# A change to a kernel

A Trainium2 kernel in Tile. Each change is traced through the code before it is run; then its result is given, and at the end why.

## The inputs

From the reference program:

~~~python
D_MODEL = 1024
BATCH = 1
SEQ = 1024
DEPTH = 2
GRID_W = 64
CTX_LEN = 256
BR_W = 512
D_A = BR_W
N_A = 64
H_A = D_A // N_A
R_DECAY = 64
R_ICLR = 64
GN_EPS = 64e-5
D_B = BR_W
CONV_K = 3
H_C = 4
DH_C = 64
DV_C = 2 * DH_C
D_QC = H_C * 2 * DH_C
D_C = H_C * DV_C
Q_BLOCK = 128
ROPE_BASE = 10000.0
N_BRANCH = 3
RMS_EPS = 1e-6
IN_WIDTHS = (D_A, D_A, D_A, R_DECAY, R_DECAY, R_ICLR, R_ICLR, D_A,
             D_B, D_B, D_B, D_B,
             D_QC, D_QC, D_C, D_C,
             N_BRANCH * D_MODEL)
N_IN = 4 * D_A + 2 * R_DECAY + 2 * R_ICLR + 4 * D_B + 2 * D_QC + 2 * D_C + N_BRANCH * D_MODEL
kernel_name = "hybrid_rwkv7_shortconv_diffattn_prefix_dit"
_drawn_inputs = setup_inputs
def setup_inputs(seed: int = 0) -> dict:
    key = jax.random.key(seed)
    ks = jax.random.split(key, 26)
    L, D = DEPTH, D_MODEL
    def nrm(k, shape, scale):
        return jax.random.normal(k, shape, jnp.float32) * scale
    return {
        "x": nrm(ks[0], (BATCH, SEQ, D), 1.0),
        "c": nrm(ks[1], (BATCH, D), 1.0),
        "ctx": nrm(ks[2], (BATCH, CTX_LEN, D), 1.0),
        "c_ctx": nrm(ks[3], (D,), 1.0),
        "w_mod": nrm(ks[4], (L, D, 3 * D), 0.5 * D ** -0.5),
        "b_mod": nrm(ks[5], (L, 3 * D), 0.02),
        "norm_g": 1.0 + nrm(ks[6], (L, D), 0.02),
        "w_in": nrm(ks[7], (L, D, N_IN), D ** -0.5),
        "decay_w0": jax.random.uniform(ks[8], (L, 2, D_A), jnp.float32, -5.0, 1.0),
        "decay_up": nrm(ks[9], (L, 2, R_DECAY, D_A), 0.1 * R_DECAY ** -0.5),
        "iclr_a0": nrm(ks[10], (L, 2, D_A), 0.5),
        "iclr_up": nrm(ks[11], (L, 2, R_ICLR, D_A), 0.1 * R_ICLR ** -0.5),
        "k_k": 0.85 + nrm(ks[12], (L, D_A), 0.05),
        "k_a": 1.0 + nrm(ks[13], (L, D_A), 0.05),
        "r_k": nrm(ks[14], (L, H_A, N_A), 0.1),
        "gn_g": 1.0 + nrm(ks[15], (L, D_A), 0.02),
        "gn_b": nrm(ks[16], (L, D_A), 0.02),
        "conv_w": nrm(ks[17], (L, CONV_K, D_B), CONV_K ** -0.5),
        "conv_b": nrm(ks[18], (L, D_B), 0.02),
        "qk_norm_g": 1.0 + nrm(ks[19], (L, 2, DH_C), 0.02),
        "lambda_qk": nrm(ks[20], (L, 4, DH_C), 0.1),
        "subln_g": 1.0 + nrm(ks[21], (L, DV_C), 0.02),
        "w_branch": nrm(ks[22], (L, N_BRANCH, BR_W, D), BR_W ** -0.5),
        "w_out": nrm(ks[23], (L, D, D), D ** -0.5),
    }
def setup_inputs(seed=0):
    import zlib
    import numpy as np
    out = dict(_drawn_inputs(seed))
    spreads = {}
    factors = {'norm_g': 4.55,
     'decay_up': 52.409,
     'iclr_up': 7.914,
     'k_k': 59.08,
     'k_a': 37.131,
     'gn_g': 64.0,
     'gn_b': 64.0,
     'conv_b': 43.564,
     'qk_norm_g': 26.201,
     'lambda_qk': 8.0,
     'subln_g': 64.0,
     'iclr_a0': 3.448}
    for name, (base, spread) in spreads.items():
        noise = np.random.default_rng([zlib.crc32(name.encode()), seed]).standard_normal(out[name].shape)
        drawn = base * np.exp(spread * noise) if base else spread * noise
        out[name] = __import__('jax').numpy.asarray(drawn.astype(out[name].dtype))
    for name, factor in factors.items():
        out[name] = (out[name] * factor).astype(out[name].dtype)
    return out
~~~

## The kernel

This version passes the check below. Parts that the changes do not touch are left out, as marked.

~~~python
import math
from contextlib import ExitStack
import concourse.bass as bass
import concourse.tile as tile
from concourse import mybir
from concourse._compat import with_exitstack
F32 = mybir.dt.float32
F32R = mybir.dt.float32r
I32 = mybir.dt.int32
AF = mybir.ActivationFunctionType
ALU = mybir.AluOpType
AX = mybir.AxisListType
PSUM = bass.MemoryType.PSUM
DRAM = bass.MemoryType.DRAM
NL = 2
T = 1280
TL = 1024
GROUPS = {True: [(0, 512), (512, 512), (1024, 256)], False: [(0, 512), (512, 512)]}
KAPPA = math.exp(-0.5)
FTH = 1
B_LW, B_KR, B_V, B_QD, B_KD, B_VD, B_UC, B_GZ, B_ZA, B_ZC, B_G = 0, 1, 5, 7, 9, 11, 13, 17, 21, 23, 25
V_W0, V_A0, V_KK, V_KA, V_RK, V_GG, V_GB, V_CW, V_CB, V_NG, V_BM, V_SG, NV = (
    0, 8, 16, 20, 24, 28, 32, 36, 48, 52, 60, 84, 85)
C_ID, C_BO, C_CM, C_MASK, C_ONE, C_SELB, C_SEL, C_E, C_J, NCONST = (
    0, 128, 256, 384, 512, 544, 672, 674, 930, 1058)
@with_exitstack
def tile_backbone(ctx: ExitStack, tc: tile.TileContext, xT_in, cond_in, w_mod, vecs, w_in, d_up, a_up,
                  qkg, lqk, w_br, w_out, consts, rope, out):
    nc = tc.nc
    te, ve, se, gp, dma = nc.tensor, nc.vector, nc.scalar, nc.gpsimd, nc.sync
    def pool(name, bufs=1, space=None, es=ctx):
        kw = {} if space is None else {"space": space}
        return es.enter_context(tc.tile_pool(name=name, bufs=bufs, **kw))
    const = pool("const")
# ... lines 35 to 40 left out
    def pj_tile():
        pjn[0] += 1
        return pjs[pjn[0] // 2 % len(pjs)].tile([128, 512], F32, tag="pj", name="pjt")
    cst = const.tile([128, NCONST], F32, name="cst")
# ... lines 45 to 51 left out
    jrev = cst[:, C_J:C_J + 128]
    sel2 = cst[:, C_SEL:C_SEL + 2]
    eye4 = cst[:, C_E:C_E + 256].rearrange("p (i m) -> p i m", m=8)
    eps = const.tile([128, 4], F32, name="eps")
    for i, v in enumerate((1e-6, 1e-12, 64e-5, 0.5)):
        ve.memset(eps[:, i:i + 1], v)
    rst = const.tile([128, 8, 64], F32, name="rst")
    ve.memset(rst, 1.0)
    ve.memset(rst[:, :, 0:1], 0.0)
    sc32 = const.tile([128, 8, 32], F32, name="sc32")
    ve.memset(sc32, 0.0)
    def dtile(shape, name):
        return dr.tile(shape, F32, name=name)
# ... lines 65 to 77 left out
    o_dr = [[dtile([128, T], f"o{l}_{h}") for h in range(4)] for l in range(NL)]
    hT = [None]
    def big_pair(nm, groups):
        tiles = {}
        for g, (t0, n) in enumerate(GROUPS[True]):
            if (t0, n) in groups:
                tiles[t0] = [big.tile([128, 8, n], F32R, tag=f"big{x}{g}", name=f"{nm}{x}{g}") for x in "hl"]
        return tiles
    def tok(tiles, k, t0, n):
        base = 0 if t0 < 512 else 512 if t0 < 1024 else 1024
        return tuple(t[:, k, t0 - base:t0 - base + n] for t in tiles[base])
    def split(hi, lo, src):
        se.copy(out=hi, in_=src)
        ve.tensor_tensor(out=lo, in0=src, in1=hi, op=ALU.subtract)
    def wblock(src, nk=8):
        res = []
        for q in range(nk // 4):
            raw = wp.tile([128, 4, 256], F32, tag="wraw", name="wraw", bufs=2)
            dma.dma_start(out=raw, in_=src[:, 4 * q:4 * q + 4, :])
            hi = wp.tile([128, 4, 256], F32R, tag="whi", name="whi", bufs=3)
            lo = wp.tile([128, 4, 256], F32R, tag="wlo", name="wlo", bufs=3)
            split(hi, lo, raw)
            res.append((hi, lo))
        return res
    def mm3(ps, terms):
        n = 3 * len(terms)
        c = 0
        for (sh, sl), (mh, ml) in terms:
            for a, b in ((sh, mh), (sh, ml), (sl, mh)):
                te.matmul(out=ps, lhsT=a, rhs=b, start=(c == 0), stop=(c == n - 1))
                c += 1
    def cm_group(w, j, mov, t0, n):
        ps = pj_tile()
        terms = []
        for k in range(4 * len(w)):
            hi, lo = w[k // 4]
            s = slice(128 * j, 128 * j + 128)
            terms.append(((hi[:, k % 4, s], lo[:, k % 4, s]),
                          tok(mov, k, t0, n) if isinstance(mov, dict) else
                          (mov[0][:, k, t0:t0 + n], mov[1][:, k, t0:t0 + n])))
        mm3(ps[:, :n], terms)
        return ps[:, :n]
    def cm_block(w, j, mov, groups, cb):
        for t0, n in groups:
            cb(cm_group(w, j, mov, t0, n), t0, n)
    def tm_block(w, pairs, cb, late=lambda f: f()):
        for i0 in pairs:
            ps = pj_tile().rearrange("p (e f) -> p e f", e=2)
            for e in range(2):
                t0 = (i0 + e) * 128
                terms = []
                for k in range(8):
                    hi, lo = w[k // 4]
                    terms.append((tok(hT[0], k, t0, 128),
                                  (hi[:, k % 4, :], lo[:, k % 4, :])))
                mm3(ps[:, e, :], terms)
            late(lambda ps=ps, i0=i0: cb(ps, i0))
    def rsqrt_to(o, src, scale, ei, tmp):
        se.activation(out=tmp, in_=src, func=AF.Ln, scale=scale, bias=0.0 if ei is None else eps[:, ei:ei + 1])
        se.activation(out=o, in_=tmp, func=AF.Exp, scale=-0.5)
    def newton(rs, x, scale, tmp):
        ve.tensor_tensor(out=tmp, in0=rs, in1=rs, op=ALU.mult)
        ve.scalar_tensor_tensor(out=tmp, in0=x, scalar=-0.5 * scale, in1=tmp, op0=ALU.mult, op1=ALU.mult)
        ve.scalar_tensor_tensor(out=rs, in0=tmp, scalar=1.5, in1=rs, op0=ALU.add, op1=ALU.mult)
    def rsqrt_small(o, x, tmp):
        ve.tensor_scalar(out=tmp.bitcast(I32), in0=x.bitcast(I32), scalar1=1, scalar2=None, op0=ALU.logical_shift_right)
        ve.tensor_scalar(out=o.bitcast(I32), in0=tmp.bitcast(I32), scalar1=-1.0, scalar2=float(0x5f3759df),
                         op0=ALU.mult, op1=ALU.add)
        for _ in range(3):
            newton(o, x, 1.0, tmp)
    ones_t = const.tile([128, 128], F32, name="ones_t")
    ve.memset(ones_t, 1.0)
    cond = const.tile([128, 8, 2], F32, name="cond")
    cth = const.tile([128, 8, 2], F32, name="cth")
    dma.dma_start(out=cond, in_=cond_in)
    se.activation(out=cth, in_=cond, func=AF.Tanh, scale=0.5)
    ve.tensor_scalar(out=cth, in0=cth, scalar1=0.5, scalar2=0.5, op0=ALU.mult, op1=ALU.add)
    ve.tensor_tensor(out=sc32[:, :, 0:2], in0=cth, in1=cond, op=ALU.mult)
    vec, modT, G, up, hv = [], [], [], [], []
    for l in range(NL):
        vec.append(small.tile([128, NV], F32, name=f"vec{l}"))
        dma.dma_start(out=vec[l], in_=vecs[l])
        modT.append(small.tile([128, 24, 2], F32, name=f"modT{l}"))
        G.append(small.tile([128, 8, 2], F32, name=f"G{l}"))
        hv.append(small.tile([128, NV], F32, name=f"hv{l}"))
        ve.tensor_scalar(out=hv[l], in0=vec[l], scalar1=0.5, scalar2=None, op0=ALU.mult)
    def mod_stage(l, blocks, tags=(("wm", 1),)):
        for x, b in enumerate(blocks):
            ps = pj_tile()
            tag, nb = tags[x % len(tags)]
            raw = wp.tile([128, 8, 128], F32, tag=tag, name="wm", bufs=nb)
            dma.dma_start(out=raw, in_=w_mod[l, b])
            for k in range(8):
                g = k % 4
                te.matmul(out=ps[32 * g:32 * g + 32, 0:128], lhsT=sc32[:, k, :], rhs=raw[:, k, :],
                          start=(k < 4), stop=(k >= 4), skip_group_check=True)
            mr = small.tile([128, 128], F32, tag="mr", name="mr", bufs=2)
            ve.tensor_copy(out=mr, in_=ps[:, 0:128])
            pm = pj_tile()
            te.matmul(out=pm[:, 0:2], lhsT=mr, rhs=sel2, start=True, stop=True)
            m = modT[l][:, b, :]
            ve.tensor_scalar(out=m, in0=pm[:, 0:2], scalar1=vec[l][:, V_BM + b:V_BM + b + 1], scalar2=None, op0=ALU.add)
            if 8 <= b < 16:
                ve.tensor_scalar(out=G[l][:, b - 8, :], in0=m, scalar1=1.0, scalar2=vec[l][:, V_NG + b - 8:V_NG + b - 7],
                                 op0=ALU.add, op1=ALU.mult)
            elif b >= 16:
                ve.tensor_scalar(out=m, in0=m, scalar1=0.5, scalar2=None, op0=ALU.mult)
    def norm_stage(l, xt, groups, sp, pps):
        for t0, n in groups:
            ci = 1 if t0 >= TL else 0
            ps = pps.tile([128, 512], F32, tag="st", name="st")
            for k in range(8):
                sq = sp.tile([128, 512], F32, tag="sq", name="sq", bufs=2)
                se.activation(out=sq[:, :n], in_=xt[k][:, t0:t0 + n], func=AF.Square)
                g = k % 4
                te.matmul(out=ps[32 * g:32 * g + 32, :n], lhsT=one32, rhs=sq[:, :n], start=(k < 4), stop=(k >= 4),
                          skip_group_check=True)
            st = sp.tile([128, 512], F32, tag="sts", name="sts", bufs=1)
            ve.tensor_copy(out=st[:, :n], in_=ps[:, :n])
            ps2 = pps.tile([128, 512], F32, tag="st", name="st")
            te.matmul(out=ps2[:, :n], lhsT=selb, rhs=st[:, :n], start=True, stop=True)
            rs = sp.tile([128, 512], F32, tag="rs", name="rs", bufs=1)
            ve.tensor_scalar(out=st[:, :n], in0=ps2[:, :n], scalar1=1.0 / 1024, scalar2=1e-6, op0=ALU.mult, op1=ALU.add)
            t = sp.tile([128, 512], F32, tag="ht", name="ht", bufs=2)
            rsqrt_to(rs[:, :n], st[:, :n], 1.0, None, t[:, :n])
            newton(rs[:, :n], st[:, :n], 1.0, t[:, :n])
            for k in range(8):
                t = sp.tile([128, 512], F32, tag="ht", name="ht", bufs=2)
                ve.scalar_tensor_tensor(out=t[:, :n], in0=xt[k][:, t0:t0 + n], scalar=G[l][:, k, ci:ci + 1],
                                        in1=rs[:, :n], op0=ALU.mult, op1=ALU.mult)
                sh = modT[l][:, k, ci:ci + 1]
                hi, lo = tok(hT[0], k, t0, n)
                se.activation(out=hi, in_=t[:, :n], func=AF.Identity, bias=sh)
                ve.scalar_tensor_tensor(out=lo, in0=t[:, :n], scalar=sh, in1=hi, op0=ALU.add, op1=ALU.subtract)
    lam = [None]
    dd_all = [None]
    def proj_stage(l, lowp, les):
        full = l < NL - 1
        gall, gq = GROUPS[True], GROUPS[full]
        tall = list(range(0, 10, 2))
        tq = tall if full else list(range(0, 8, 2))
        h_ = hT[0]
        es = ExitStack()
        p1 = pool("p1", es=es)
        ps = pool("p1s", bufs=2, space=PSUM, es=es)
        def t512(tag, bufs=2, n=512, dt=F32):
            return p1.tile([128, n], dt, tag=tag, name=tag, bufs=bufs)
        low = [[lowp.tile([128, T], F32R, tag=f"low{i}{d}", name=f"low{i}{d}") for d in range(2)] for i in range(2)]
        w = wblock(w_in[l, B_LW])
        for t0, n in [gall[y] for y in ((1, 2, 0) if l else (0, 1, 2))]:
            for i in range(2):
                p = cm_group(w, i, h_, t0, n)
                tl = lowp.tile([128, 512], F32, tag="tl", name="tl")
                se.activation(out=tl[:, :n], in_=p, func=AF.Copy if i else AF.Tanh)
                ll = lowp.tile([128, 512], F32R, tag="ll", name="ll")
                for d in range(2):
# ... lines 234 to 238 left out
        oka = p1.tile([128, 4], F32, tag="oka", name="oka")
        ve.tensor_scalar(out=oka, in0=hv[l][:, V_KA:V_KA + 4], scalar1=-1.0, scalar2=1.0, op0=ALU.mult, op1=ALU.add)
        def streams(pr, t0, n, uh, ul, ksb, kk, r):
            nc_ = n // 64
            for d in range(2):
                c0 = (1280 - t0 - n) // 64 if d else (0 if t0 >= TL else 4 + t0 // 64)
                rev = (lambda a: a[:, :n][:, ::-1]) if d else (lambda a: a[:, :n])
                c3 = lambda a: rev(a).rearrange("p (c t) -> p c t", t=64)
                f3 = lambda a: a[:, :n].rearrange("p (c t) -> p c t", t=64)
                tws = []
                for i, o in enumerate((V_W0, V_A0)):
                    pw = ps.tile([128, 512], F32, tag="pw", name="pw")
                    h = slice(64 * d, 64 * d + 64)
                    te.matmul(out=pw[:, :n], lhsT=uh[:, 2 * i + d, :], rhs=low[i][d][:, t0:t0 + n], start=True, stop=False)
                    te.matmul(out=pw[:, :n], lhsT=ul[h, 2 * i + d, :], rhs=low[i][d][h, t0:t0 + n], start=False, stop=True)
                    tw = t512(f"tw{i}", bufs=1)
                    c = o + 4 * d + pr
                    se.activation(out=tw[:, :n], in_=rev(pw), func=AF.Tanh, scale=0.5, bias=hv[l][:, c:c + 1])
                    tws.append(tw)
                tw, ta = tws
                se.activation(out=tw[:, :n], in_=tw[:, :n], func=AF.Identity, scale=0.5, bias=eps[:, 3:4])
                af = t512("af", bufs=1)
                se.activation(out=af[:, :n], in_=ta[:, :n], func=AF.Identity, scale=hv[l][:, V_KA + pr:V_KA + pr + 1],
                              bias=oka[:, pr:pr + 1])
                cs = t512("cs", bufs=1)
                ve.tensor_tensor_scan(out=cs[:, :n], data0=rst.rearrange("p c t -> p (c t)")[:, :n], data1=tw[:, :n],
                                      initial=0.0, op0=ALU.mult, op1=ALU.add)
                ce = p1.tile([128, 8, 65], F32, tag="ce", name="ce", bufs=1)
                gp.memset(ce[:, :, 0:1], 1.0)
                se.activation(out=ce[:, :nc_, 1:65], in_=f3(cs), func=AF.Exp, scale=-KAPPA)
                ic = t512("ic", bufs=1)
                se.activation(out=ic[:, :n], in_=cs[:, :n], func=AF.Exp, scale=KAPPA)
                gp.tensor_copy(out=dd_all[0][:, c0:c0 + nc_, 4 * d + pr], in_=ce[:, :nc_, 64])
                kr = p1.tile([128, 8, 2, 64], F32, tag="kr", name="kr", bufs=1)
                ve.scalar_tensor_tensor(out=kr[:, :nc_, 0, :], in0=c3(kk), scalar=-0.5, in1=ce[:, :nc_, 0:64],
                                        op0=ALU.mult, op1=ALU.mult)
                dst = kr_dr[l][c0:c0 + nc_, :, 4 * d + pr, :].rearrange("c p f -> p c f")
                if r is not None:
                    ve.tensor_tensor(out=kr[:, :nc_, 1, :], in0=c3(r), in1=ce[:, :nc_, 1:65], op=ALU.mult)
                    dma.dma_start(out=dst, in_=kr[:, :nc_].rearrange("p c s t -> p c (s t)"))
                else:
                    dma.dma_start(out=dst[:, :, 0:64], in_=kr[:, :nc_, 0, :])
                bk = p1.tile([128, 8, 2, 64], F32, tag="bkt", name="bkt", bufs=1)
# ... lines 282 to 291 left out
        for b in range(2):
            for pr in (2 * b, 2 * b + 1):
                w = wblock(w_in[l, B_KR + pr])
                uraw = wp.tile([128, 4, 128], F32, tag="wm", name="uraw", bufs=1)
# ... lines 296 to 300 left out
                uh = p1.tile([128, 4, 128], F32R, tag="uh", name="uh", bufs=1)
                ul = p1.tile([128, 4, 128], F32R, tag="ul", name="ul", bufs=1)
                split(uh, ul, uraw)
                bons[pr] = p1.tile([128, T], F32, tag="bon", name="bon", bufs=2)
                for t0, n in gall:
# ... lines 306 to 311 left out
                    pss = ps.tile([128, 512], F32, tag="st", name="st")
# ... lines 313 to 316 left out
                    ve.scalar_tensor_tensor(out=kk[:, :n], in0=ksb[:, :n], scalar=kkc, in1=rs[:, :n],
                                            op0=ALU.mult, op1=ALU.mult)
                    r = None
                    if full or t0 < TL:
                        p = cm_group(w, 1, h_, t0, n)
                        r = t512("r")
                        se.copy(out=r[:, :n], in_=p)
                        rk = t512("rk", bufs=1)
                        ve.scalar_tensor_tensor(out=rk[:, :n], in0=p, scalar=vec[l][:, V_RK + pr:V_RK + pr + 1],
                                                in1=ksb[:, :n], op0=ALU.mult, op1=ALU.mult)
                        pss = ps.tile([128, 512], F32, tag="st", name="st")
                        te.matmul(out=pss[:, :n], lhsT=bones, rhs=rk[:, :n], start=True, stop=True)
                        se.activation(out=bons[pr][:, t0:t0 + n], in_=pss[:, :n], func=AF.Copy, scale=0.5)
                    streams(pr, t0, n, uh, ul, ksb, kk, r)
                if pr % 2 == 0:
                    w = wblock(w_in[l, B_VD + pr // 2])
                    def cb_vd(p, i0):
                        vt = t512("r").rearrange("p (e f) -> p e f", e=2)
                        se.copy(out=vt, in_=p)
                        dma.dma_start(out=vd_dr[l][pr // 2][i0 * 128:i0 * 128 + 256, :].rearrange(
                            "(i p) f -> p i f", p=128), in_=vt)
                    tm_block(w, tall, cb_vd)
            w = wblock(w_in[l, B_V + b])
            for j in range(2):
                pr = 2 * b + j
                def cb_v(p, t0, n):
                    vcm = t512("r")
                    se.copy(out=vcm[:, :n], in_=p)
                    if full or t0 < TL:
                        bv = t512("ksb")
                        ve.tensor_tensor(out=bv[:, :n], in0=p, in1=bons[pr][:, t0:t0 + n], op=ALU.mult)
                        dma.dma_start(out=bv_dr[l][pr][:, t0:t0 + n], in_=bv[:, :n])
                    pt = ps.tile([128, 512], F32, tag="tr", name="tr")
                    for c in range(n // 128):
                        te.transpose(out=pt[:, 128 * c:128 * c + 128], in_=vcm[:, 128 * c:128 * c + 128], identity=ident)
                    src = pt
                    for d in range(2):
                        if d:
                            src = ps.tile([128, 512], F32, tag="tr", name="vrev")
                            te.matmul(out=src[:, :n], lhsT=jrev, rhs=vst[:, :n], start=True, stop=True)
                        vst = t512("kk")
                        se.copy(out=vst[:, :n], in_=src[:, :n])
                        for p_ in range(2):
# ... lines 360 to 364 left out
        les.close()
        es = ExitStack()
        p1 = pool("p1b", es=es)
        ps = pool("p1bs", bufs=2, space=PSUM, es=es)
        es.callback(pjs.pop)
        pjs.append(pool("pjb", bufs=2, space=PSUM, es=es))
        gq_sb = p1.tile([128, 2, 2, 64], F32, tag="gq", name="gq")
        cs_t = p1.tile([128, 2, 10, 64], F32, tag="rope", name="ropet")
        tab = p1.tile([128, 2, 2, 10, 64], F32, tag="tab", name="tab")
# ... lines 374 to 379 left out
        for s, (blk, tl, dst) in enumerate(((B_QD, tq, q_dr[l]), (B_KD, tall, k_dr[l]))):
            for b in range(2):
                w = wblock(w_in[l, blk + b])
                held = []
                def cb_qk(p, i0):
                    held.append((p, i0))
                    if len(held) == 2 or i0 == tl[-1]:
                        rot(held[:])
                        held.clear()
                def rot(ps_):
                    m = len(ps_)
                    ss, lr, rq = (p1.tile([128, 2, 8, 1], F32, tag=t, name=t, bufs=2) for t in ("ss", "lr", "rq"))
                    for x, (p, i0) in enumerate(ps_):
                        sq = t512("sq")
                        se.activation(out=sq, in_=p.rearrange("p e f -> p (e f)"), func=AF.Square)
                        ve.tensor_reduce(out=ss[:, x], in_=sq.rearrange("p (g d) -> p g d", d=64), axis=AX.X, op=ALU.add)
                    ve.tensor_scalar(out=ss[:, :m], in0=ss[:, :m], scalar1=1.0 / 64, scalar2=1e-6, op0=ALU.mult,
                                     op1=ALU.add)
                    rsqrt_small(rq[:, :m], ss[:, :m], lr[:, :m])
                    for x, (p, i0) in enumerate(ps_):
                        rot1(p, i0, rq[:, x])
                def rot1(p, i0, rq):
                    xn = t512("xn")
                    ve.tensor_tensor(out=xn.rearrange("p (g d) -> p g d", d=64),
                                     in0=p.rearrange("p e (g d) -> p (e g) d", d=64),
                                     in1=rq.to_broadcast([128, 8, 64]), op=ALU.mult)
                    x4 = xn.rearrange("p (e g d) -> p e g d", e=2, d=64)
                    m1 = t512("m1")
                    m2 = t512("m2")
                    for o, e in ((m1, 0), (m2, 1)):
                        tb_ = tab[:, s, e, i0:i0 + 2, :].unsqueeze(2).to_broadcast([128, 2, 4, 64])
                        ve.tensor_tensor(out=o.rearrange("p (e g d) -> p e g d", e=2, d=64), in0=x4, in1=tb_,
                                         op=ALU.mult)
                    ro = t512("ro")
                    j3 = lambda a: a.rearrange("p (g j f) -> p g j f", j=2, f=16)
                    ve.tensor_tensor(out=j3(ro), in0=j3(m1), in1=j3(m2)[:, :, ::-1, :], op=ALU.add)
                    pt = ps.tile([128, 2, 2, 128], F32, tag="tr", name="tr")
                    for hh in range(2):
                        for e in range(2):
                            te.transpose(out=pt[:, hh, e, :], in_=ro[:, 256 * e + 128 * hh:256 * e + 128 * hh + 128],
                                         identity=ident)
                    qt = p1.tile([128, 2, 256], F32, tag="qt", name="qt", bufs=2)
                    se.copy(out=qt, in_=pt.rearrange("p h e t -> p h (e t)"))
                    for hh in range(2):
                        dma.dma_start(out=dst[2 * b + hh][:, i0 * 128:i0 * 128 + 256], in_=qt[:, hh, :])
                tm_block(w, tl, cb_qk)
        es.close()
        es = ExitStack()
        p1 = pool("p1c", es=es)
        es.callback(pjs.pop)
        pjs.append(pool("pjc", bufs=2, space=PSUM, es=es))
        mods = [(l, b) for b in range(16, 24)] + [(l + 1, b) for b in range(16) if l < NL - 1]
        def mod_next():
            if mods:
                m, mb_ = mods.pop(0)
                mod_stage(m, [mb_])
        hvl = hv[l]
        def off(t0):
            return t0 + 1 if t0 < TL else t0 + 3
        for pr in range(4):
            cu = p1.tile([128, T + 4], F32, tag="cu", name="cu", bufs=2)
            cv = p1.tile([128, T], F32, tag="cv", name="cv", bufs=2)
# ... lines 442 to 444 left out
            for t0, n in gq:
                u = t512("u")
                se.copy(out=u[:, :n], in_=cm_group(w, 0, h_, t0, n))
                ve.tensor_tensor(out=cu[:, off(t0):off(t0) + n], in0=cm_group(w, 1, h_, t0, n), in1=u[:, :n],
                                 op=ALU.mult)
                mod_next()
            cw = [hvl[:, V_CW + 4 * i + pr:V_CW + 4 * i + pr + 1] for i in range(3)]
            cb = hvl[:, V_CB + pr:V_CB + pr + 1]
            for t0, n in gq:
                o = off(t0)
                d = cv[:, t0:t0 + n]
                se.activation(out=d, in_=cu[:, o:o + n], func=AF.Identity, scale=cw[1], bias=cb)
                ve.scalar_tensor_tensor(out=d, in0=cu[:, o - 1:o - 1 + n], scalar=cw[0], in1=d, op0=ALU.mult, op1=ALU.add)
                ve.scalar_tensor_tensor(out=d, in0=cu[:, o + 1:o + 1 + n], scalar=cw[2], in1=d, op0=ALU.mult, op1=ALU.add)
            w = wblock(w_in[l, B_GZ + pr])
            for t0, n in gq:
                d = cv[:, t0:t0 + n]
                ve.tensor_tensor(out=d, in0=cm_group(w, 0, h_, t0, n), in1=d, op=ALU.mult)
                p = cm_group(w, 1, h_, t0, n)
                th = t512("th")
                se.activation(out=th[:, :n], in_=p, func=AF.Tanh, scale=0.5)
                ve.scalar_tensor_tensor(out=th[:, :n], in0=th[:, :n], scalar=1.0, in1=p, op0=ALU.add, op1=ALU.mult)
                ve.tensor_tensor(out=d, in0=th[:, :n], in1=d, op=ALU.mult)
                dma.dma_start(out=y_dr[l][pr][:, t0:t0 + n], in_=d)
                mod_next()
        es.close()
    def rwkv_stage(l):
        full = l < NL - 1
        es = ExitStack()
        rp = pool("rp", es=es)
        pre = pool("pre", bufs=2, space=PSUM, es=es)
        chn = pool("chn", bufs=1, space=PSUM, es=es)
        units = [(d, pr, p) for d in range(2) for pr in range(4) for p in range(2)]
        f8 = lambda a: a.rearrange("p d a v -> p (d a) v")
        def prep(c):
            y = full or c >= 4
            ny = 128 if y else 64
            kr = rp.tile([128, 8, 128], F32, tag="kr", name="kr", bufs=3)
            bkT = rp.tile([128, 8, 128], F32, tag="bkT", name="bkT", bufs=1)
            uv = rp.tile([128, 2, 2, 4, 64], F32, tag="uv", name="uv", bufs=2)
            dma.dma_start(out=bkT, in_=bk_dr[l][c])
            dma.dma_start(out=kr[:, :, 0:ny], in_=kr_dr[l][c, :, :, 0:ny])
            fw = 1024 + 64 * c if c < 4 else 64 * c - 256
            bw = 128 * ((1216 - 64 * c) // 128) + 64 * (c % 2)
            for d, row in enumerate((fw, bw)):
# ... lines 490 to 492 left out
            mb = rp.tile([128, 2, 2, 4, 128], F32, tag="mb", name="mb", bufs=3)
            mk = mask[:, 0:ny].unsqueeze(1).to_broadcast([128, 4, ny])
            for d in range(2):
                for p in range(2):
                    pa = pre.tile([128, 4, 128], F32, tag="pre", name="pa")
                    s = slice(64 * p, 64 * p + 64)
                    for pr in range(4):
                        te.matmul(out=pa[:, pr, 0:ny], lhsT=bkT[s, 4 * d + pr, :], rhs=kr[s, 4 * d + pr, 0:ny],
                                  start=True, stop=True)
                    ve.tensor_tensor(out=mb[:, d, p, :, 0:ny], in0=pa[:, :, 0:ny], in1=mk, op=ALU.mult)
            dg = rp.tile([128, 2, 4, 32], F32, tag="dg", name="dg", bufs=1)
# ... lines 504 to 507 left out
            bk = rp.tile([128, 2, 4, 128], F32, tag="bk", name="bk", bufs=2)
            for d in range(2):
                pt = pre.tile([128, 4, 128], F32, tag="pre", name="pt")
                for pr in range(4):
                    te.transpose(out=pt[:, pr, :], in_=bkT[:, 4 * d + pr, :], identity=ident)
                se.copy(out=bk[:, d], in_=pt)
            atf = rp.tile([128, 8, 132], F32, tag="at", name="at", bufs=1)
# ... lines 515 to 519 left out
            R = rp.tile([128, 32, 8], F32, tag="R", name="R", bufs=1)
            P = rp.tile([128, 4 * 7 * 28], F32, tag="P", name="P", bufs=1)
            t4 = rp.tile([128, 8, 4, 4], F32, tag="t4", name="t4", bufs=1)
# ... lines 523 to 525 left out
            def view(a, b, c):
                return P[:, 0:a * b * c].rearrange("p (a b c) -> p a b c", b=b, c=c)
            for i in (2, 1, 0):
                n = 4 - i
# ... lines 530 to 533 left out
            for b in range(7, -1, -1):
                i0, i1 = 4 * b, 4 * b + 4
                nm, n = 7 - b, 28 - 4 * b
                if n:
                    pv = view(4, nm, n)
                    ve.tensor_tensor(out=pv, in0=at[:, i1:32, i0:i1].rearrange("p j i -> p i j").unsqueeze(2)
                                     .to_broadcast([128, 4, nm, n]),
                                     in1=R[:, i1:32, b + 1:8].rearrange("p j m -> p m j").unsqueeze(1)
                                     .to_broadcast([128, 4, nm, n]), op=ALU.mult)
                    ve.tensor_reduce(out=R[:, i0:i1, b + 1:8], in_=pv, axis=AX.X, op=ALU.add)
                pv = view(4, nm + 1, 4)
                ve.tensor_tensor(out=pv, in0=t4[:, b].unsqueeze(2).to_broadcast([128, 4, nm + 1, 4]),
                                 in1=R[:, i0:i1, b:8].rearrange("p k m -> p m k").unsqueeze(1)
                                 .to_broadcast([128, 4, nm + 1, 4]), op=ALU.mult)
                ve.tensor_reduce(out=R[:, i0:i1, b:8], in_=pv, axis=AX.X, op=ALU.add)
            tt = rp.tile([128, 8, 32], F32, tag="tt", name="tt", bufs=2)
            ve.transpose(out=tt.rearrange("p u (m x) -> p m u x", x=4), in_=R.rearrange("p i m -> p m i"))
            return y, kr, mb, bk, uv, tt
        def chain(c, st, S, yst):
            y, kr, mb, bk, uv, tt = st
            half = [slice(64 * p, 64 * p + 64) for p in range(2)]
            X = chn.tile([128, 2, 4, 64], F32, tag="X", name="X")
            for d, pr, p in units:
                te.matmul(out=X[half[1 - p], d, pr, :], lhsT=mb[half[p], d, p, pr, 0:64], rhs=uv[half[p], d, p, pr, :],
                          start=(d == 0 and pr == 0), stop=False, skip_group_check=True)
            for d, pr, p in units:
                te.matmul(out=X[half[1 - p], d, pr, :], lhsT=kr[half[p], 4 * d + pr, 0:64], rhs=S[half[p], d, pr, :],
                          start=False, stop=False, skip_group_check=True)
            U = chn.tile([128, 2, 4, 64], F32, tag="U", name="U")
            for q in range(2):
                x1 = rp.tile([128, 2, 4, 64], F32, tag="xs", name="xs", bufs=1)
# ... lines 565 to 580 left out
            D = chn.tile([128, 2, 4, 64], F32, tag="D", name="D")
# ... lines 582 to 584 left out
            Sn = rp.tile([128, 2, 4, 64], F32, tag="S", name="S", bufs=2)
# ... lines 586 to 588 left out
            if y:
                Y = chn.tile([128, 2, 4, 64], F32, tag="Y", name="Y")
# ... lines 591 to 603 left out
        S = rp.tile([128, 2, 4, 64], F32, tag="S", name="S", bufs=2)
        ve.memset(S, 0.0)
        sts = [prep(0), prep(1)]
        for c in range(20):
            if c % 2 == 0:
                yst = rp.tile([128, 2, 4, 128], F32, tag="yst", name="yst", bufs=1)
            S = chain(c, sts.pop(0), S, yst)
# ... lines 611 to 613 left out
    def z_stage(l, sp):
        gq = GROUPS[l < NL - 1]
        for blk, dst in ((B_ZA, za_dr[l]), (B_ZC, zc_dr[l])):
            for b in range(2):
                w = wblock(w_in[l, blk + b])
                for j in range(2):
                    def cb_z(p, t0, n):
                        th = sp.tile([128, 512], F32, tag="fth", name="fth", bufs=FTH)
                        se.activation(out=th[:, :n], in_=p, func=AF.Tanh, scale=0.5)
                        ve.scalar_tensor_tensor(out=th[:, :n], in0=th[:, :n], scalar=1.0, in1=p, op0=ALU.add,
                                                op1=ALU.mult)
                        dma.dma_start(out=dst[2 * b + j][:, t0:t0 + n], in_=th[:, :n])
                    cm_block(w, j, hT[0], gq, cb_z)
    def g_stage(l, sp):
        gq = GROUPS[l < NL - 1]
        for i in range(3):
            for b in range(4):
                w = wblock(w_in[l, B_G + 4 * i + b])
                for j in range(2):
                    def cb_g(p, t0, n):
                        th = sp.tile([128, 512], F32, tag="fth", name="fth", bufs=FTH)
                        se.activation(out=th[:, :n], in_=p, func=AF.Tanh, scale=0.5)
                        dma.dma_start(out=th_dr[l][i][2 * b + j][:, t0:t0 + n], in_=th[:, :n])
                    cm_block(w, j, hT[0], gq, cb_g)
    def attn_stage(l):
# ... lines 639 to 644 left out
        lq = ap.tile([128, 4, 64], F32, tag="lq", name="lq")
        lm = ap.tile([128, 4], F32, tag="lm", name="lm")
# ... lines 647 to 651 left out
        ve.tensor_tensor(out=lm[:, 2:3], in0=lm[:, 1:2], in1=lm[:, 0:1], op=ALU.subtract)
        ve.tensor_scalar(out=lm[:, 3:4], in0=lm[:, 2:3], scalar1=-lam_init, scalar2=None, op0=ALU.add)
        nlam = lm[:, 3:4]
        for h in range(4):
            kd = []
            for c in range(2):
                raw = ap.tile([128, T], F32, tag="araw", name="araw", bufs=1)
                for e in range(2):
                    dma.dma_start(out=raw[64 * e:64 * e + 64, :], in_=k_dr[l][h][64 * c:64 * c + 64, :])
                kh = ap.tile([128, T], F32R, tag=f"kh{c}", name="kh")
                kl = ap.tile([128, T], F32R, tag=f"kl{c}", name="kl")
                split(kh, kl, raw)
                kd.append((kh, kl))
            vh = ap.tile([128, 10, 128], F32R, tag="vh", name="vh")
            vl = ap.tile([128, 10, 128], F32R, tag="vl", name="vl")
            raw = ap.tile([128, 10, 128], F32, tag="araw", name="araw", bufs=1)
# ... lines 668 to 670 left out
            for qb in range(5 if full else 4):
# ... lines 672 to 676 left out
                qraw = ap.tile([128, 2, 256], F32, tag="qraw", name="qraw", bufs=1)
# ... lines 678 to 680 left out
                qs = ap.tile([128, 2, 256], F32R, tag="qs", name="qs", bufs=2)
                se.copy(out=qs, in_=qraw)
                ve.tensor_tensor(out=qs[64:128], in0=qraw[64:128], in1=qs[64:128], op=ALU.subtract)
                ath = ap.tile([128, 10, 256], F32R, tag="ath", name="ath", bufs=1)
                atl = ap.tile([128, 10, 256], F32R, tag="atl", name="atl", bufs=1)
                for e in range(2):
                    ex, sm = [], []
                    for c in range(2):
                        mx = ap.tile([128, 4], F32, tag="mx", name="mx", bufs=4)
                        tiles = []
                        for x0, (c0, n) in enumerate(chunks):
                            s = pss.tile([128, 512], F32, tag="s", name="s")
# ... lines 693 to 701 left out
                        p = ap.tile([128, T], F32, tag=f"p{c}", name="p", bufs=2 - c)
                        sums = ap.tile([128, 4], F32, tag="sums", name="sums", bufs=4)
# ... lines 704 to 716 left out
                    for k0 in range(0, nkt, 4):
                        m = min(4, nkt - k0)
                        pt = pst.tile([128, 4, 128], F32, tag="at", name="at")
# ... lines 720 to 725 left out
                po = pst.tile([128, 256], F32, tag="at", name="o")
                mm3(po, [((vh[:, kt0 + k, :], vl[:, kt0 + k, :]), (ath[:, k, :], atl[:, k, :])) for k in range(nkt)])
                y = ap.tile([128, 256], F32, tag="oy", name="oy", bufs=1)
# ... lines 729 to 731 left out
    def branch_stage(l, mg):
# ... lines 733 to 739 left out
        sgc = bp.tile([128, 1], F32, tag="sgc", name="sgc")
        ve.tensor_scalar(out=sgc, in0=hv[l][:, V_SG:V_SG + 1], scalar1=1.0 - lam_init, scalar2=None, op0=ALU.mult)
        def rt(tag, bufs=2):
            return bp.tile([128, 4, 512], F32, tag=tag, name=tag, bufs=bufs)
        def y_a(yh, yl, t0, n, o):
# ... lines 745 to 747 left out
            for pr in range(4):
                ve.tensor_tensor(out=a[:, pr, :n], in0=a[:, pr, :n], in1=b[:, pr, :n], op=ALU.add)
                pc = pps.tile([128, 512], F32, tag="st", name="pc")
# ... lines 751 to 753 left out
                pv = pps.tile([128, 512], F32, tag="st", name="st")
# ... lines 755 to 757 left out
            for pr in range(4):
                bv, za = (bp.tile([128, 512], F32, tag=t, name=t, bufs=2) for t in ("rbv", "rza"))
# ... lines 760 to 768 left out
        def y_b(yh, yl, t0, n, o):
            for pr in range(4):
                a = bp.tile([128, 512], F32, tag="rza", name="rza", bufs=2)
                dma.dma_start(out=a[:, :n], in_=y_dr[l][pr][:, t0:t0 + n])
                split(yh[:, pr, o:o + n], yl[:, pr, o:o + n], a[:, :n])
        def y_c(yh, yl, t0, n, o):
            a, b = rt("ra", 1), rt("rb", 1)
            for h in range(4):
                dma.dma_start(out=a[:, h, :n], in_=o_dr[l][h][:, t0:t0 + n])
                se.activation(out=b[:, h, :n], in_=a[:, h, :n], func=AF.Square)
                pv = pps.tile([128, 512], F32, tag="st", name="st")
# ... lines 780 to 782 left out
            for h in range(4):
                zc = bp.tile([128, 512], F32, tag="rza", name="rza", bufs=2)
# ... lines 785 to 791 left out
        def ystep(p0, pn, n_, i):
            yh = bp.tile([128, 4, 512], F32R, tag="yh", name="yh", bufs=2)
            yl = bp.tile([128, 4, 512], F32R, tag="yl", name="yl", bufs=2)
            ysrc[i](yh, yl, p0, pn, 0)
            return yh, yl
        ys = ystep(*steps[0])
        acc = None
        for x, (p0, pn, n_, i) in enumerate(steps):
            nxt = ystep(*steps[x + 1]) if x + 1 < len(steps) else None
            if n_ == 0:
                acc = bp.tile([128, 8, 512], F32, tag="acc", name="acc", bufs=1)
            for b in range(4):
                w = wblock(w_br[l, i, b], nk=4)
                for j in range(2):
                    db = 2 * b + j
                    th = bp.tile([128, 512], F32, tag="th", name="th", bufs=2)
                    dma.dma_start(out=th[:, :pn], in_=th_dr[l][i][db][:, p0:p0 + pn])
                    def cb(p, t0, n):
                        tn = th[:, t0:t0 + n]
                        if n_ == 0:
                            ve.scalar_tensor_tensor(out=acc[:, db, t0:t0 + n], in0=tn, scalar=1.0, in1=p,
                                                    op0=ALU.add, op1=ALU.mult)
                            return
                        ve.scalar_tensor_tensor(out=tn, in0=tn, scalar=1.0, in1=p, op0=ALU.add, op1=ALU.mult)
                        (gp if pn == 256 else ve).tensor_tensor(out=acc[:, db, t0:t0 + n], in0=tn,
                                                                in1=acc[:, db, t0:t0 + n], op=ALU.add)
                        if n_ == 2:
                            split(*tok(mg, db, p0 + t0, n), acc[:, db, t0:t0 + n])
# ... lines 820 to 822 left out
    def out_stage(l, mg, xn, groups, op):
        full = l < NL - 1
        for b in range(4):
            w = wblock(w_out[l, b])
            for j in range(2):
                db = 2 * b + j
                for t0, n in groups:
                    xr = op.tile([128, 512], F32, tag="xr", name="xr", bufs=2)
# ... lines 831 to 842 left out
    xt = xp.tile([128, 8, T], F32, tag="x", name="x0")
# ... lines 844 to 850 left out
    for l in range(NL):
        dd_all[0] = small.tile([128, 20, 8], F32, tag="dd", name="dd")
# ... lines 853 to 868 left out
        if l < NL - 1:
            xp = pool(f"xp{l + 1}", es=es2)
            xn = xp.tile([128, 8, T], F32, tag="x", name=f"x{l + 1}")
# ... lines 872 to 881 left out
_UNITS = ([12, 13] + [u for p in range(4) for u in (4 + p, p)] + list(range(8, 12)) + list(range(34, 46))
          + [u for p in range(4) for u in (26 + p, 22 + p)] + [u for p in range(4) for u in (18 + p, 30 + p)]
          + list(range(14, 18)) + list(range(46, 74)))
def _layout(inputs):
# ... lines 886 to 922 left out
    col = np.tile(np.arange(64), rows).astype(f)
# ... lines 924 to 933 left out
_INS = ["xT", "cond", "w_mod", "vecs", "w_in", "d_up", "a_up", "qkg", "lqk", "w_br", "w_out", "consts", "rope"]
def kernel(**inputs):
# ... lines 936 to 943 left out
    for name in _INS:
        a = laid[name]
        arrays[f"in_{name}_dram"] = a
        args.append(nc.dram_tensor(f"in_{name}_dram", a.shape, _mybir.dt.from_np(a.dtype), kind="ExternalInput").ap())
    args.append(nc.dram_tensor("out_0_dram", (8, 128, TL), F32, kind="ExternalOutput").ap())
# ... lines 949 to 954 left out
~~~

## The check

Each version is built for the chip and then run in the instruction-level simulator with its race detector on. The run must end, and the outputs must be finite and agree with the reference within bounds. A version can fail by a data race, a semaphore race, a deadlock, NaN or inf, wrong values, a read of memory that it has not written, or a refusal by the build. The simulator fills memory that was never written with NaN and refuses most reads of bytes that still belong to an earlier tile. Tile gives a tile its slot at its first write; tiles of one tag take their slots in the order in which the code first writes them, while other ready work may be reordered; a deadlock over slots is found when the kernel is built.

## Change 1, to the kernel above

~~~diff
--- before.py
+++ after.py
@@ -18,6 +18,7 @@
 GROUPS = {True: [(0, 512), (512, 512), (1024, 256)], False: [(0, 512), (512, 512)]}
 KAPPA = math.exp(-0.5)
 FTH = 1
+QKD = 1
 B_LW, B_KR, B_V, B_QD, B_KD, B_VD, B_UC, B_GZ, B_ZA, B_ZC, B_G = 0, 1, 5, 7, 9, 11, 13, 17, 21, 23, 25
 V_W0, V_A0, V_KK, V_KA, V_RK, V_GG, V_GB, V_CW, V_CB, V_NG, V_BM, V_SG, NV = (
     0, 8, 16, 20, 24, 28, 32, 36, 48, 52, 60, 84, 85)
@@ -99,13 +100,27 @@
             split(hi, lo, raw)
             res.append((hi, lo))
         return res
+    late = []
+    def defer(f, n=1):
+        late.append([n, f])
+    def run_late(ins=None):
+        due = []
+        for e in late[:]:
+            e[0] -= 1
+            if ins is None or e[0] <= 0:
+                due.append(e[1])
+                late.remove(e)
+        for f in due:
+            with tc.issue_after(ins) if ins is not None else ExitStack():
+                f()
     def mm3(ps, terms):
         n = 3 * len(terms)
         c = 0
         for (sh, sl), (mh, ml) in terms:
             for a, b in ((sh, mh), (sh, ml), (sl, mh)):
-                te.matmul(out=ps, lhsT=a, rhs=b, start=(c == 0), stop=(c == n - 1))
+                i = te.matmul(out=ps, lhsT=a, rhs=b, start=(c == 0), stop=(c == n - 1))
                 c += 1
+        return i.ins
     def cm_group(w, j, mov, t0, n):
         ps = pj_tile()
         terms = []
@@ -115,12 +130,12 @@
             terms.append(((hi[:, k % 4, s], lo[:, k % 4, s]),
                           tok(mov, k, t0, n) if isinstance(mov, dict) else
                           (mov[0][:, k, t0:t0 + n], mov[1][:, k, t0:t0 + n])))
-        mm3(ps[:, :n], terms)
+        run_late(mm3(ps[:, :n], terms))
         return ps[:, :n]
     def cm_block(w, j, mov, groups, cb):
         for t0, n in groups:
             cb(cm_group(w, j, mov, t0, n), t0, n)
-    def tm_block(w, pairs, cb, late=lambda f: f()):
+    def tm_block(w, pairs, cb):
         for i0 in pairs:
             ps = pj_tile().rearrange("p (e f) -> p e f", e=2)
             for e in range(2):
@@ -130,8 +145,9 @@
                     hi, lo = w[k // 4]
                     terms.append((tok(hT[0], k, t0, 128),
                                   (hi[:, k % 4, :], lo[:, k % 4, :])))
-                mm3(ps[:, e, :], terms)
-            late(lambda ps=ps, i0=i0: cb(ps, i0))
+                i = mm3(ps[:, e, :], terms)
+            run_late(i)
+            cb(ps, i0)
     def rsqrt_to(o, src, scale, ei, tmp):
         se.activation(out=tmp, in_=src, func=AF.Ln, scale=scale, bias=0.0 if ei is None else eps[:, ei:ei + 1])
         se.activation(out=o, in_=tmp, func=AF.Exp, scale=-0.5)
@@ -161,7 +177,7 @@
         G.append(small.tile([128, 8, 2], F32, name=f"G{l}"))
         hv.append(small.tile([128, NV], F32, name=f"hv{l}"))
         ve.tensor_scalar(out=hv[l], in0=vec[l], scalar1=0.5, scalar2=None, op0=ALU.mult)
-    def mod_stage(l, blocks, tags=(("wm", 1),)):
+    def mod_stage(l, blocks, tags=(("wm", 1),), behind=False):
         for x, b in enumerate(blocks):
             ps = pj_tile()
             tag, nb = tags[x % len(tags)]
@@ -173,15 +189,20 @@
                           start=(k < 4), stop=(k >= 4), skip_group_check=True)
             mr = small.tile([128, 128], F32, tag="mr", name="mr", bufs=2)
             ve.tensor_copy(out=mr, in_=ps[:, 0:128])
-            pm = pj_tile()
-            te.matmul(out=pm[:, 0:2], lhsT=mr, rhs=sel2, start=True, stop=True)
-            m = modT[l][:, b, :]
-            ve.tensor_scalar(out=m, in0=pm[:, 0:2], scalar1=vec[l][:, V_BM + b:V_BM + b + 1], scalar2=None, op0=ALU.add)
-            if 8 <= b < 16:
-                ve.tensor_scalar(out=G[l][:, b - 8, :], in0=m, scalar1=1.0, scalar2=vec[l][:, V_NG + b - 8:V_NG + b - 7],
-                                 op0=ALU.add, op1=ALU.mult)
-            elif b >= 16:
-                ve.tensor_scalar(out=m, in0=m, scalar1=0.5, scalar2=None, op0=ALU.mult)
+            def fold(b=b, ps=ps, mr=mr):
+                pm = ps[:, 128:130]
+                te.matmul(out=pm, lhsT=mr, rhs=sel2, start=True, stop=True)
+                m = modT[l][:, b, :]
+                ve.tensor_scalar(out=m, in0=pm, scalar1=vec[l][:, V_BM + b:V_BM + b + 1], scalar2=None, op0=ALU.add)
+                if 8 <= b < 16:
+                    ve.tensor_scalar(out=G[l][:, b - 8, :], in0=m, scalar1=1.0,
+                                     scalar2=vec[l][:, V_NG + b - 8:V_NG + b - 7], op0=ALU.add, op1=ALU.mult)
+                elif b >= 16:
+                    ve.tensor_scalar(out=m, in0=m, scalar1=0.5, scalar2=None, op0=ALU.mult)
+            if behind:
+                defer(fold)
+            else:
+                fold()
     def norm_stage(l, xt, groups, sp, pps):
         for t0, n in groups:
             ci = 1 if t0 >= TL else 0
@@ -410,9 +431,11 @@
                         tb_ = tab[:, s, e, i0:i0 + 2, :].unsqueeze(2).to_broadcast([128, 2, 4, 64])
                         ve.tensor_tensor(out=o.rearrange("p (e g d) -> p e g d", e=2, d=64), in0=x4, in1=tb_,
                                          op=ALU.mult)
-                    ro = t512("ro")
+                    ro = t512("ro", bufs=4)
                     j3 = lambda a: a.rearrange("p (g j f) -> p g j f", j=2, f=16)
                     ve.tensor_tensor(out=j3(ro), in0=j3(m1), in1=j3(m2)[:, :, ::-1, :], op=ALU.add)
+                    defer(lambda dst=dst, b=b: turn(ro, i0, dst, b), QKD)
+                def turn(ro, i0, dst, b):
                     pt = ps.tile([128, 2, 2, 128], F32, tag="tr", name="tr")
                     for hh in range(2):
                         for e in range(2):
@@ -423,6 +446,7 @@
                     for hh in range(2):
                         dma.dma_start(out=dst[2 * b + hh][:, i0 * 128:i0 * 128 + 256], in_=qt[:, hh, :])
                 tm_block(w, tl, cb_qk)
+        run_late()
         es.close()
         es = ExitStack()
         p1 = pool("p1c", es=es)
@@ -432,7 +456,7 @@
         def mod_next():
             if mods:
                 m, mb_ = mods.pop(0)
-                mod_stage(m, [mb_])
+                mod_stage(m, [mb_], behind=True)
         hvl = hv[l]
         def off(t0):
             return t0 + 1 if t0 < TL else t0 + 3
@@ -467,6 +491,7 @@
                 ve.tensor_tensor(out=d, in0=th[:, :n], in1=d, op=ALU.mult)
                 dma.dma_start(out=y_dr[l][pr][:, t0:t0 + n], in_=d)
                 mod_next()
+        run_late()
         es.close()
     def rwkv_stage(l):
         full = l < NL - 1
~~~

### Trace

1. Hunks in order.
 - (a) `QKD = 1`, a constant.
 - (b) New `late` list, `defer`, `run_late`. `mm3` keeps the last matmul and returns `i.ins`.
 - (c) `cm_group` calls `run_late(mm3(...))` before it returns the PSUM slice.
 - (d) `tm_block` loses its `late` parameter; it calls `run_late(i)`, then `cb(ps, i0)` directly.
 - (e) `mod_stage` gains `behind`. Its tail becomes `fold`, and `pm` moves from a second "pj" tile to `ps[:, 128:130]` of the first.
 - (f) `ro` goes to four slots. Its transposes, copy and stores move to `turn`, deferred by `QKD`.
 - (g) `run_late()` is added before `es.close()` of p1b.
 - (h) `mod_next` passes `behind=True`.
 - (i) `run_late()` is added before `es.close()` of p1c.

2. `run_late` by hand. One entry `[1, f]`, with `ins` given: `e[0] -= 1` gives 0, so it is due and removed. The loop walks `late[:]`, so removal skips nothing. The functions run after the loop; neither `fold` nor `turn` calls `cm_group`, `tm_block` or `defer`, so there is no recursion. With `ins=None` everything is due, under an empty `ExitStack`. The conditional expression after `with` selects one context manager. The removed `late` parameter of `tm_block` only had a default: both printed calls, `tm_block(w, tall, cb_vd)` and `tm_block(w, tl, cb_qk)`, pass three arguments, and the default called its function at once. Direct `cb(ps, i0)` is therefore the same thing.

3. Does `mm3` always bind `i`? Terms number at least 4 in the calls from `cm_group` and `tm_block` (`nk=4`), so there it does. `issue_after(ins)` adds edges without a semaphore only to instructions on the engine of `ins`, here PE. Data waits of the deferred code on other engines still come from tile accesses. The wrapper's `.ins` attribute is not shown elsewhere; nothing printed contradicts it.

4. Do the `turn` lambdas capture the right values? `ro` and `i0` are locals of one `rot1` call, so each lambda has its own. `dst=dst, b=b` are taken at the time of the `rot1` call. Middle case: the last `turn` of s=0, b=1 runs in the first `tm_block` trip of s=1, b=0. It holds `q_dr[l]` and b=1, so it stores to `q_dr[l][2]` and `[3]`. The name `turn` is rebound per b, but its body takes those values as parameters. `ps` and `p1` inside it are the p1bs and p1b pools until the close.

5. Trips of `tm_block` with `tl=[0,2,4,6,8]`.
 - i0=0: matmuls, `run_late` handles earlier entries, hold.
 - i0=2: matmuls, nothing due, `rot` defers two turns.
 - i0=4: matmuls, both turns run, hold.
 - i0=6: `rot` of two, two deferred.
 - i0=8: matmuls, both turns run, then `rot` of one, one deferred.
 - Next b, i0=0: that one runs.
 For `tq` of four pairs, two remain for the next block's first trip. At most two `ro` tiles await transposing when another `rot` begins none: the earlier turns have always been emitted first. Four slots exceed that need. The very last one (s=1, b=1) is flushed by `run_late()` before `es.close()`, so every column of `q_dr` and `k_dr` that `tl` covers is still written before the pools go.

6. Can the edges close a cycle with PSUM slots? At i0=4 the matmul's "pj" slot waits for an older tile. The held tiles are released by Square and the `xn` multiply in `rot`, on ScalarE and VectorE. Neither waits for `turn`. Turn waits for the matmul of i0=4, for `ro`, and for a "tr" slot. "tr" has two slots, freed by `se.copy` into `qt`, freed in turn by stores. A later `ro` waits for older transposes, whose predecessor matmul needs only older `rot` reads. All edges point backward in code order; no cycle.

7. Does the changed count of `pj_tile` calls hurt? `mod_stage` now takes one tile rather than two, so the parity of `pjn[0] // 2` shifts. The base pool's lines are left out; pjb and pjc have two slots. In p1b at most two "pj" tiles are held. In any run of tiles, pools alternate in pairs, and a pool's next tile needs one of that pool's two slots free. For a shifted start A B B A A, the tile after a held pair falls on a slot whose previous user is already consumed in earlier code. It does not need a held tile that the code consumes later: with pair 0 and pair 1 held, `rot` is emitted before pair 2 is written.

8. Fold in p1c. `mod_next` runs after a group and writes `ps`; `mr` is copied. The next `cm_group` takes another "pj" tile, runs 24 matmuls, then `fold` under `issue_after`. The mod tile is kept for one more tile. The following tile is first written either into the same pool's other slot or into the other pool, so it does not need the mod tile freed. Its slot's earlier user is a projection tile already read. No wait for `fold` sits in front of `ins`. Two `mod_next` calls always have two `cm_group` calls between them, so one `fold` is pending and `mr` (two slots) suffices.

9. Is `ps[:, 128:130]` sound? The bank holds 512 fp32 columns. The mod groups wrote columns 0..127 in four quadrants with `start=(k < 4)`, `stop=(k >= 4)`, all finished, and `mr` has copied them. The Trainium skill's PSUM page says a first matmul clears written bits over the bank in the quadrants it writes, not the data; nothing accumulates there afterwards. The fold matmul reads `mr`, which depends on the copy, so the copy precedes the write to the bank. The output is [128, 2] from `mr` [128,128] and `sel2` [128,2], the same shapes as before. VectorE reads one PSUM tensor plus an SBUF pointer scalar, which is legal.

10. Are modulation values complete before use? `fold(b=b, ps=ps, mr=mr)` binds per block, and `l` is `mod_stage`'s own argument. Layer 0: 24 calls (4 × 6) for 8 + 16 = 24 blocks; the last fold comes after the final `mod_next` through `run_late()`. Layer 1: 16 calls for 8 blocks. Thus `modT` 16..23 and next-layer `G` are traced before stages that come after `proj_stage`. The early `mod_stage` callers are in lines left out; their default `behind=False` folds at once.

11. Does `cm_group` elsewhere drain something early? In p1, z, g, branch and out stages `late` is empty, because both sections flush. In p1c a `fold` traced before the consumer of the returned slice touches a different tile.

12. Space: `ro` adds 2 × 2 KiB to p1b. Printed p1b tiles come to roughly 44 KiB, while p1 held `bon`, `kr`, `bkt`, many 2 KiB tiles and `lowp`'s four 5 KiB tiles, the latter closed before p1b. No new PSUM bank is taken. The total cannot be formed; the growth is small.

13. Weighing. No step found a lost value, unordered access or cycle. The riskiest new access is the fold's write into the still-held mod tile behind the next group; it is closed by the copy to `mr` and by `fold` running inside the very next `cm_group`. Small doubts remain over the left-out base pool and the `.ins` handle. A pass is forecast.

Verdict before the run: it passes the check (chance of passing: 88 in 100).

### Result

The version passed the check.

## Why change 1 passed

A near version produced NaN or inf:

~~~text
NonfiniteError: q0_0_108 has 16384 nan elements, 100%
~~~

From that version to this one:

~~~diff
--- before.py
+++ after.py
@@ -435,5 +435,5 @@
                     j3 = lambda a: a.rearrange("p (g j f) -> p g j f", j=2, f=16)
                     ve.tensor_tensor(out=j3(ro), in0=j3(m1), in1=j3(m2)[:, :, ::-1, :], op=ALU.add)
-                    defer(lambda: turn(ro, i0, dst, b), QKD)
+                    defer(lambda dst=dst, b=b: turn(ro, i0, dst, b), QKD)
                 def turn(ro, i0, dst, b):
                     pt = ps.tile([128, 2, 2, 128], F32, tag="tr", name="tr")
~~~

The easiest place to break was the delayed `turn`. With `QKD = 1` the last pair of a block is not stored in that block: it waits in `late` until `run_late(i)` in the next `tm_block` trip, or until `run_late()` before `es.close()`. By then the loops `for s, (blk, tl, dst)` and `for b in range(2)` may have moved on. Python closures read loop variables when called, so `defer(lambda dst=dst, b=b: turn(ro, i0, dst, b), QKD)` must freeze both. `ro` and `i0` are locals of one `rot1` call.

The near version froze neither. In layer 0, with `tl` ending at 8, the last pair of s=0, b=0 ran during b=1 and stored into `dst[2 * b + hh]` with b=1, that is heads 2 and 3. Columns 1024 to 1279 of heads 0 and 1 were then written by nobody.

The message fits: `q0_0_108` is likely layer 0, head 0 of `q_dr` (its naming line is left out), and 16384 fits 64 rows by 256 columns, one last pair for one c half (the lines that load `qraw` are left out), 100% NaN. The rule comes from the code, as Python binding. NaN for memory never written is the simulator's fill; what a chip would hold there is not shown (not run).

The trace in hindsight. The forecast was right. Step 4 decided it: it follows a block's last `turn` across the loop boundary and shows that `dst` and `b` are bound early; step 5's final flush completes the argument.

Step 8 is false at "Its slot's earlier user is a projection tile already read". If two pools of two slots alternate in pairs, a slot can return after four tiles. A trip writes three, so the tile after a `mod_stage` tile can take the slot of the previous `mod_stage` tile (the start apart). That tile's last reader is already traced two groups earlier, so the conclusion stands.

Step 3's "Terms number at least 4" does not cover the attention call of `mm3`, since `nkt` is not printed. The result settles the doubts over the base pool and `.ins` for the build and simulator.

To carry over. When stores are deferred past the loop trip that created them, check for each captured name whether it is a loop variable of an outer function, and run the last trip to see which destination and index the call uses.
